# A change to a kernel

A Trainium2 kernel in Tile. Each change is traced through the code before it is run; then its result is given, and at the end why.

## The inputs

From the reference program:

~~~python
D_MODEL = 2048
BATCH = 1
SEQ = 256
DEPTH = 1
MEM_LEN = 256
MIX_W = D_MODEL
LRU_W = MIX_W // 4
LRU_BLOCKS = 4
LRU_CONV = 4
LRU_C = 8.0
ML_W = 3 * MIX_W // 8
ML_HEADS = 4
ML_DH = ML_W // ML_HEADS
ML_QKV_BLOCK = 4
ML_CONV = 4
ML_CHUNK = 128
MO_W = MIX_W - LRU_W - ML_W
MO_HEADS = 6
MO_DH = MO_W // MO_HEADS
MOBA_BLOCK = 256
MOBA_TOPK = 3
MOBA_Q_CHUNK = 16
XA_HEADS = 4
XA_DH = 128
XA_W = XA_HEADS * XA_DH
RMS_EPS = 1e-6
LN_EPS = 1e-5
NEG_INF = -1e30
SPLIT_SIZES = (LRU_W, LRU_W, ML_W, ML_W, ML_W, ML_HEADS, ML_HEADS, MO_W, MO_W, MO_W, MO_W)
IN_COLS = sum(SPLIT_SIZES)
SPLIT_POINTS = tuple(int(v) for v in np.cumsum(SPLIT_SIZES)[:-1])
kernel_name = "hybrid_lru_mlstm_moba_block"
~~~

The reference program's inputs, by name, type and shape:

~~~text
x: float32 [1, 256, 2048]
mem: float32 [1, 256, 2048]
mix_norm_g: float32 [1, 2048]
w_in: float32 [1, 2048, 6408]
lru_conv_w: float32 [1, 4, 512]
lru_conv_b: float32 [1, 512]
lru_wa: float32 [1, 4, 128, 128]
lru_ba: float32 [1, 512]
lru_wx: float32 [1, 4, 128, 128]
lru_bx: float32 [1, 512]
lru_lambda: float32 [1, 512]
ml_conv_w: float32 [1, 4, 768]
ml_conv_b: float32 [1, 768]
ml_wq: float32 [1, 192, 4, 4]
ml_wk: float32 [1, 192, 4, 4]
ml_wv: float32 [1, 192, 4, 4]
ml_bi: float32 [1, 4]
ml_bf: float32 [1, 4]
ml_norm_g: float32 [1, 768]
w_out: float32 [1, 2048, 2048]
xa_norm_g: float32 [1, 2048]
mem_norm_g: float32 [1, 2048]
xa_wq: float32 [1, 2048, 512]
xa_wkv: float32 [1, 2048, 1024]
xa_wo: float32 [1, 512, 2048]
final_norm_g: float32 [2048]
~~~

## The kernel

This version passes the check below.

~~~python
from collections import deque
from contextlib import ExitStack
import concourse.bass as bass
import concourse.tile as tile
from concourse import mybir
from concourse._compat import with_exitstack
from concourse.masks import make_identity
F32 = mybir.dt.float32
F32R = mybir.dt.float32r
AF = mybir.ActivationFunctionType
OP = mybir.AluOpType
AX = mybir.AxisListType
PSUM = bass.MemoryType.PSUM
T = 256
D = 2048
NK = D // 128
ML_DH = 192
RMS_EPS = 1e-6
LN_EPS = 1e-5
SLOPES = [0.25, 0.0625, 0.015625, 0.00390625, 0.5, 0.125]
DH_SCALE = 128 ** -0.5
ML_SCALE = ML_DH ** -0.5
O_LX, O_LZ, O_U, O_O, O_Z, O_IF, O_Q, O_K, O_V, O_MZ = (
    0, 512, 1024, 1792, 2560, 3328, 3336, 4104, 4872, 5640)
def _cols(*starts):
    return [(s, 128) for s in starts]
def _t(off, *tiles):
    return [off + 128 * i for i in tiles]
GROUPS = [
    ("lx", "w_in", "W", "x", _cols(*_t(O_LX, 0, 1, 2, 3))),
    ("u0", "w_in", "W", "x", _cols(*_t(O_U, 0, 1, 2, 3))),
    ("u1", "w_in", "W", "x", _cols(*_t(O_U, 4, 5), *_t(O_LZ, 0, 1))),
    ("o0", "w_in", "X", "x", [(O_O, 384), (O_IF, 8)]),
    ("o1", "w_in", "X", "x", [(O_O + 384, 384)]),
    ("q0", "w_in", "W", "x", _cols(*_t(O_LZ, 2, 3), *_t(O_Q, 0, 1))),
    ("q1", "w_in", "W", "x", _cols(*_t(O_Q, 2, 3, 4, 5))),
    ("k0", "w_in", "W", "x", _cols(*_t(O_K, 0, 1, 2, 3))),
    ("k1", "w_in", "W", "x", _cols(*_t(O_K, 4, 5), *_t(O_Z, 0, 1))),
    ("z0", "w_in", "W", "x", _cols(*_t(O_Z, 2, 3, 4, 5))),
    ("v0", "w_in", "X", "x", [(O_V, 384)]),
    ("v1", "w_in", "X", "x", [(O_V + 384, 384)]),
    ("z1", "w_in", "W", "x", _cols(*_t(O_MZ, 0, 1, 2, 3))),
    ("z2", "w_in", "W", "x", _cols(*_t(O_MZ, 4, 5))),
    ("out0", "w_out", "X", "y", [(0, 512)]),
    ("out1", "w_out", "X", "y", [(512, 512)]),
    ("out2", "w_out", "X", "y", [(1024, 512)]),
    ("out3", "w_out", "X", "y", [(1536, 512)]),
    ("ck", "xa_wkv", "W", "m", _cols(0, 128, 256, 384)),
    ("cq", "xa_wq", "W", "h", _cols(0, 128, 256, 384)),
    ("cv", "xa_wkv", "X", "m", [(512, 512)]),
    ("wo0", "xa_wo", "X", "c", [(0, 512)]),
    ("wo1", "xa_wo", "X", "c", [(512, 512)]),
    ("wo2", "xa_wo", "X", "c", [(1024, 512)]),
    ("wo3", "xa_wo", "X", "c", [(1536, 512)]),
]
VEC = [("mix_g", 16), ("xa_g", 16), ("mem_g", 16), ("cw", 16), ("cb", 4), ("ba", 4), ("bx", 4),
       ("lam", 4), ("mcw", 24), ("mcb", 6), ("ng", 6), ("wq", 24), ("wk", 96), ("wv", 24), ("bif", 8)]
VO = {}
_n = 0
for _name, _w in VEC:
    VO[_name] = _n
    _n += _w
NV = _n
def _chunks():
    out, off = [], 0
    for g, (name, mat, kind, act, cols) in enumerate(GROUPS):
        n = sum(c for _, c in cols)
        nk = 4 if mat == "xa_wo" else NK
        kc = 4 if n <= 256 else 2
        for j in range(nk // kc):
            out.append((g, j, kc, n, off))
            off += kc * 128 * n
    return out, off
CHUNKS, WS_SIZE = _chunks()
@with_exitstack
def kernel_body(ctx: ExitStack, tc: tile.TileContext, xT, memT, x, mem, ws, vec_d, lw_d, fg_d, out):
    nc = tc.nc
    V, S, P, G = nc.vector, nc.scalar, nc.tensor, nc.gpsimd
    cst = ctx.enter_context(tc.tile_pool(name="cst", bufs=1))
    acts = ctx.enter_context(tc.tile_pool(name="acts", bufs=8))
    wraw = ctx.enter_context(tc.tile_pool(name="wraw", bufs=4))
    whl = ctx.enter_context(tc.tile_pool(name="whl", bufs=6))
    wk = ctx.enter_context(tc.tile_pool(name="wk", bufs=1))
    bdp = ctx.enter_context(tc.tile_pool(name="bdp", bufs=2))
    sm = ctx.enter_context(tc.tile_pool(name="sm", bufs=1))
    accp = ctx.enter_context(tc.tile_pool(name="accp", bufs=4, space=PSUM))
    psp = ctx.enter_context(tc.tile_pool(name="psp", bufs=4, space=PSUM))
    ctx.enter_context(tc.manual_schedule())
    RAW_BUFS, SPLIT_AHEAD, WARM = 4, 4, 4
    nps = [0]
    def ps():
        nps[0] += 1
        return psp.tile([128, 512], F32, tag="ps", name=f"ps{nps[0]}")
    def big(tag, *shape):
        n = 1
        for s in shape:
            n *= s
        t = wk.tile([128, 1556], F32, tag=f"w{tag}", name=f"w{tag}")
        v = t[:, :n]
        if len(shape) == 2:
            v = v.rearrange("p (a b) -> p a b", a=shape[0])
        elif len(shape) == 3:
            v = v.rearrange("p (a b c) -> p a b c", a=shape[0], b=shape[1])
        return v
    def small(name, *shape):
        t = sm.tile([128, *shape], F32, name=name, tag=name)
        return t
    def tt(out, a, b, op):
        V.tensor_tensor(out, a, b, op)
    def stt(out, a, s, b, op0, op1):
        V.scalar_tensor_tensor(out, a, s, b, op0=op0, op1=op1)
    raw, hi_w, lo_w = {}, {}, {}
    vec = cst.tile([128, NV], F32, name="vec")
    def vc(name, i, n=1):
        return vec[:, VO[name] + i:VO[name] + i + n]
    def load(i, part=(0, 1)):
        if i >= len(CHUNKS):
            return
        g, j, kc, n, off = CHUNKS[i]
        if i not in raw:
            raw[i] = wraw.tile([128, 1024], F32, tag="raw", name=f"raw{i}")
        r = raw[i]
        if i < 2:
            for kk in part:
                nc.sync.dma_start(r[:, kk * n:kk * n + n], bass.AP(tensor=ws.tensor, offset=ws.offset + off + kk * n,
                                                                  ap=[[2 * n, 128], [1, n]]))
            return
        nc.sync.dma_start(r[:, :kc * n], bass.AP(tensor=ws.tensor, offset=ws.offset + off,
                                                 ap=[[kc * n, 128], [1, kc * n]]))
    def split(i, part=(0, 1)):
        if i >= len(CHUNKS):
            return
        g, j, kc, n, off = CHUNKS[i]
        r = raw[i]
        if i in hi_w:
            h, l = hi_w[i], lo_w[i]
        else:
            h = whl.tile([128, 1024], F32R, tag="wh", name=f"wh{i}")
            l = whl.tile([128, 1024], F32R, tag="wl", name=f"wl{i}")
        if i < 2:
            for kk in part:
                sl = slice(kk * n, (kk + 1) * n)
                S.activation(h[:, sl], r[:, sl], AF.Copy)
                tt(l[:, sl], r[:, sl], h[:, sl].bitcast(F32), OP.subtract)
        elif GROUPS[g][0] == "cq":
            for kk in range(2):
                sl = slice(kk * n, (kk + 1) * n)
                gk = vc("xa_g", 2 * j + kk)
                S.activation(h[:, sl], r[:, sl], AF.Copy, scale=gk)
                stt(l[:, sl], r[:, sl], gk, h[:, sl].bitcast(F32), OP.mult, OP.subtract)
        else:
            S.activation(h[:, :kc * n], r[:, :kc * n], AF.Copy)
            tt(l[:, :kc * n], r[:, :kc * n], h[:, :kc * n].bitcast(F32), OP.subtract)
        hi_w[i], lo_w[i] = h, l
    act_hi = {"x": [None] * 8, "y": [None] * 8, "m": [None] * 8, "h": [None] * 8, "c": [None] * 2}
    act_lo = {"x": [None] * 8, "y": [None] * 8, "m": [None] * 8, "h": [None] * 8, "c": [None] * 2}
    def act_pair(which, j):
        tag = "y" if which in "ym" else "x"
        h = acts.tile([128, 512], F32R, tag="h" + tag, name=f"ah_{which}{j}")
        l = acts.tile([128, 512], F32R, tag="l" + tag, name=f"al_{which}{j}")
        act_hi[which][j], act_lo[which][j] = h, l
        return h, l
    staged = {}
    def stage_load(which, src, j, part=(0, 2)):
        k0, k1 = part
        if j % 3 == 0 and k0 == 0:
            staged["big"] = big({"x": (5, 6, 7), "m": (5, 6, 9)}[which][j // 3], 3, 2, 256)
        t = staged["big"][:, j % 3]
        staged[which, j] = t
        nc.sync.dma_start(t[:, k0:k1], src[:, 2 * j + k0:2 * j + k1, :])
    def stage_split(which, gname, j, part=(0, 2)):
        t = staged[which, j]
        h, l = act_pair(which, j) if part[0] == 0 else (act_hi[which][j], act_lo[which][j])
        for kk in range(*part):
            sl = slice(kk * 256, kk * 256 + 256)
            gk = vc(gname, 2 * j + kk)
            if which == "x" and j < 2:
                V.tensor_scalar(h[:, sl], t[:, kk, :], gk, None, op0=OP.mult)
            else:
                S.activation(h[:, sl], t[:, kk, :], AF.Copy, scale=gk)
            stt(l[:, sl], t[:, kk, :], gk, h[:, sl].bitcast(F32), OP.mult, OP.subtract)
    def split_pair(which, j, src):
        h, l = act_pair(which, j)
        S.activation(h, src, AF.Copy)
        tt(l, src, h.bitcast(F32), OP.subtract)
    acc = {}
    def mm(i):
        g, j, kc, n, off = CHUNKS[i]
        name, mat, kind, act, cols = GROUPS[g]
        h, l = hi_w.pop(i), lo_w.pop(i)
        if j == 0:
            acc[g] = [accp.tile([128, 512], F32, tag="acc", name=f"acc_{name}{b}") for b in range(2)]
        a = acc[g]
        for kk in range(kc):
            k = kc * j + kk
            xh, xl = act_hi[act][k // 2], act_lo[act][k // 2]
            first, last, b = k == 0, k == NK - 1, k % 2 * 256
            if kind == "W":
                mv_h, mv_l = xh[:, b:b + 256], xl[:, b:b + 256]
                for m in range(n // 128):
                    o = a[m // 2][:, (m % 2) * 256:(m % 2) * 256 + 256]
                    sl = slice(kk * n + m * 128, kk * n + m * 128 + 128)
                    P.matmul(o, h[:, sl], mv_h, start=first and m % 2 == 0, stop=False, skip_group_check=True)
                    P.matmul(o, h[:, sl], mv_l, start=False, stop=False, skip_group_check=True)
                    if i:
                        P.matmul(o, l[:, sl], mv_h, start=False, stop=last, skip_group_check=True)
                for m in range(n // 128 if i == 0 else 0):
                    o = a[m // 2][:, (m % 2) * 256:(m % 2) * 256 + 256]
                    sl = slice(kk * n + m * 128, kk * n + m * 128 + 128)
                    P.matmul(o, l[:, sl], mv_h, start=False, stop=False, skip_group_check=True)
            else:
                mh, ml = h[:, kk * n:kk * n + n], l[:, kk * n:kk * n + n]
                for t in range(2):
                    if name == "cv" and j == 7:
                        continue
                    o = a[t][:, :n]
                    sl = slice(b + t * 128, b + t * 128 + 128)
                    P.matmul(o, xh[:, sl], mh, start=first, stop=False)
                    P.matmul(o, xh[:, sl], ml, start=False, stop=False)
                    P.matmul(o, xl[:, sl], mh, start=False, stop=last)
        if name == "cv" and j == 7:
            for t in range(2):
                for kk in range(2):
                    sl = slice(kk * 256 + t * 128, kk * 256 + t * 128 + 128)
                    P.matmul(a[t], xh[:, sl], h[:, kk * n:kk * n + n], start=False, stop=False)
                    P.matmul(a[t], xh[:, sl], l[:, kk * n:kk * n + n], start=False, stop=False)
                    P.matmul(a[t], xl[:, sl], h[:, kk * n:kk * n + n], start=False, stop=kk == 1)
    warm = small("warm", 2)
    V.memset(warm, 0.0)
    S.activation(warm, warm, AF.Copy)
    load(0, (0,))
    stage_load("x", xT, 0, (0, 1))
    nc.scalar.dma_start(vec, vec_d)
    stage_load("x", xT, 0, (1, 2))
    load(0, (1,))
    for j in range(1, 3):
        stage_load("x", xT, j)
        load(j)
    ones = cst.tile([128, 256], F32, name="ones")
    V.memset(ones, 1.0)
    p = ps()
    for _ in range(WARM):
        P.matmul(p[:, :256], ones[:, :128], ones, start=True, stop=True)
    ident = cst.tile([128, 128], F32, name="ident")
    make_identity(nc, ident)
    lw = big(9, 8, 128)
    def iota_dist(tile_ap, base):
        n = tile_ap.shape[-1]
        G.iota(tile_ap, pattern=[[-1, n]], base=base, channel_multiplier=1, allow_small_or_imprecise_dtypes=True)
        G.affine_select(tile_ap, tile_ap, pattern=[[-1, n]], compare_op=OP.is_ge, fill=1e32, base=base,
                        channel_multiplier=1)
    dmask = cst.tile([128, 32, 4], F32, name="dmask")
    bd = {}
    def expand(name, blk):
        t = bdp.tile([128, 6, 128], F32, name=f"bd_{name}", tag="bd")
        bd[name] = t
        for c in range(6):
            G.tensor_tensor(t[:, c, :].rearrange("p (b o) -> p b o", o=4), dmask,
                            blk(c)[:, None, :].to_broadcast([128, 32, 4]), OP.mult)
    def late_consts():
        G.memset(dmask, 1.0)
        G.affine_select(dmask, dmask, pattern=[[-4, 32], [0, 4]], compare_op=OP.is_ge, fill=0.0, base=0,
                        channel_multiplier=1)
        G.affine_select(dmask, dmask, pattern=[[4, 32], [0, 4]], compare_op=OP.is_ge, fill=0.0, base=3,
                        channel_multiplier=-1)
        qk, tmp = small("wqk", 6, 4), small("wqk_t", 6, 4)
        wq = vc("wq", 0, 24).rearrange("p (c o) -> p c o", o=4)
        wk_ = vc("wk", 0, 96).rearrange("p (c d o) -> p c d o", d=4, o=4)
        for o in range(4):
            dst = tmp if o else qk
            G.tensor_tensor(dst, wk_[:, :, :, o], wq[:, :, o:o + 1].to_broadcast([128, 6, 4]), OP.mult)
            if o:
                G.tensor_tensor(qk, qk, tmp, OP.add)
        expand("qk", lambda c: qk[:, c, :])
        expand("v", lambda c: vc("wv", 4 * c, 4))
    half = small("half", 8)
    V.memset(half, -0.5)
    def rstd_of(out_t, ssq, n, eps):
        V.tensor_scalar(out_t, ssq, 1.0 / n, eps, op0=OP.mult, op1=OP.add)
        w = out_t.shape[-1]
        G.tensor_tensor(out_t, out_t, half[:, :w], OP.pow)
    def log1p(out_t, e, name):
        n = e.shape[-1]
        s, q, s2 = small(name + "_s", n), small(name + "_q", n), small(name + "_s2", n)
        V.tensor_scalar(q, e, 2.0, None, op0=OP.add)
        V.reciprocal(q, q)
        tt(s, e, q, OP.mult)
        tt(s2, s, s, OP.mult)
        V.tensor_scalar(q, s2, 1.0 / 15.0, None, op0=OP.mult)
        for c in (13, 11, 9, 7, 5, 3):
            stt(q, q, 1.0 / c, s2, OP.add, OP.mult)
        stt(q, q, 1.0, s, OP.add, OP.mult)
        V.tensor_scalar(out_t, q, 2.0, None, op0=OP.mult)
    sp8, nsp8 = small("sp8", 4), small("nsp8", 4)
    def softplus_lam():
        lam = vc("lam", 0, 4)
        e, m = small("sp_e", 4), small("sp_m", 4)
        stt(e, lam, -1.0, lam, OP.mult, OP.max)
        S.activation(e, e, AF.Exp, scale=-1.0)
        log1p(sp8, e, "sp")
        V.tensor_scalar(m, lam, -1.0, 0.0, op0=OP.mult, op1=OP.max)
        tt(sp8, sp8, m, OP.add)
        V.tensor_scalar(sp8, sp8, 8.0, None, op0=OP.mult)
        V.tensor_scalar(nsp8, sp8, -1.0, None, op0=OP.mult)
    rstd = {}
    rrow = {}
    sq = {}
    def square(which, j):
        t = staged[which, j]
        if j == 0:
            sq[which] = small("mask", 512)
            S.activation(sq[which], t.rearrange("p a b -> p (a b)"), AF.Square)
        else:
            q = small("yt", 512)
            S.activation(q, t.rearrange("p a b -> p (a b)"), AF.Square)
            G.tensor_tensor(sq[which], sq[which], q, OP.add)
        if j == 7:
            G.tensor_tensor(sq[which][:, :256], sq[which][:, :256], sq[which][:, 256:], OP.add)
    def stats(which):
        p = ps()
        for t in range(2):
            P.matmul(p[:, t:t + 1], sq[which][:, t * 128:t * 128 + 128], ones[:, 0:1], start=True, stop=True)
        r = small(f"rstd_{which}", 2)
        rstd[which] = r
        rstd_of(r, p[:, 0:2], D, RMS_EPS)
        d = small("yt", 512)[:, :256].rearrange("p (a b) -> p a b", a=2)
        for t in range(2):
            V.tensor_scalar(d[:, t, :], ident, r[:, t:t + 1], None, op0=OP.mult)
        yield
        p = ps()
        P.matmul(p[:, :256], ones[:, :128], d.rearrange("p a b -> p (a b)"), start=True, stop=True)
        rr = small("rrow", 256)
        rrow[which] = rr
        S.activation(rr, p[:, :256], AF.Copy)
    def rb(which):
        return rrow[which][:, None, :].to_broadcast([128, 2, 256])
    def bank(a, b):
        return a[b].rearrange("p (a b) -> p a b", a=2)
    L = {}
    def lru_evac(a):
        xp = big(1, 4, 259)
        L["xp"] = xp
        V.memset(xp[:, :, 0:3], 0.0)
        for b in range(2):
            tt(xp[:, 2 * b:2 * b + 2, 3:259], bank(a, b), rb("x"), OP.mult)
        yield
    def lru_core():
        xp = L["xp"]
        xc = big(2, 4, 256)
        for c in range(4):
            S.activation(xc[:, c, :], xp[:, c, 0:256], AF.Identity, scale=vc("cw", 4 * c), bias=vc("cb", c))
            for j in range(1, 4):
                stt(xc[:, c, :], xp[:, c, j:j + 256], vc("cw", 4 * c + j), xc[:, c, :], OP.mult, OP.add)
            yield
        r, ig = big(3, 4, 256), big(4, 4, 256)
        for c in range(4):
            p = ps()
            P.matmul(p[:, :256], lw[:, c, :], xc[:, c, :], start=True, stop=True)
            P.matmul(p[:, 256:], lw[:, 4 + c, :], xc[:, c, :], start=True, stop=True)
            S.activation(r[:, c, :], p[:, :256], AF.Sigmoid, bias=vc("ba", c))
            S.activation(ig[:, c, :], p[:, 256:], AF.Sigmoid, bias=vc("bx", c))
            if c % 2:
                yield
        aa, th = big(5, 4, 256), big(6, 4, 256)
        for c in range(4):
            S.activation(aa[:, c, :], r[:, c, :], AF.Exp, scale=nsp8[:, c:c + 1])
            S.activation(th[:, c, :], r[:, c, :], AF.Tanh, scale=sp8[:, c:c + 1])
            if c % 2:
                yield
        tt(r, aa, aa, OP.mult)
        yield
        stt(th, r, 1.0, th, OP.add, OP.mult)
        yield
        S.activation(th, th, AF.Sqrt)
        tt(ig, ig, xc, OP.mult)
        yield
        tt(ig, th, ig, OP.mult)
        yield
        for c in range(4):
            V.tensor_tensor_scan(r[:, c, :], aa[:, c, :], ig[:, c, :], 0.0, op0=OP.mult, op1=OP.add)
        L["h"] = r
        yield
    def silu_evac(dst, a, b):
        tt(dst, bank(a, b), rb("x"), OP.mult)
        S.activation(dst, dst, AF.Silu)
    def lru_z(a, b, c):
        if c == 0:
            L["sz"] = big(1, 4, 256)
        silu_evac(L["sz"][:, c:c + 2, :], a, b)
        yield
    def lru_y():
        for j in range(2):
            yt = small("yt", 512)
            tt(yt, L["h"][:, 2 * j:2 * j + 2, :].rearrange("p a b -> p (a b)"),
               L["sz"][:, 2 * j:2 * j + 2, :].rearrange("p a b -> p (a b)"), OP.mult)
            split_pair("y", j, yt)
            yield
    M = {}
    def u_evac(a, b, c):
        if c == 0:
            M["u"] = big(7, 6, 259)
            V.memset(M["u"][:, :, 0:3], 0.0)
        tt(M["u"][:, c:c + 2, 3:259], bank(a, b), rb("x"), OP.mult)
        yield
    def ml_conv():
        u, uc = M["u"], big(8, 6, 256)
        M["uc"] = uc
        for c in range(6):
            S.activation(uc[:, c, :], u[:, c, 0:256], AF.Identity, scale=vc("mcw", 4 * c), bias=vc("mcb", c))
            for j in range(1, 4):
                stt(uc[:, c, :], u[:, c, j:j + 256], vc("mcw", 4 * c + j), uc[:, c, :], OP.mult, OP.add)
            yield
        for c in range(0, 6, 2):
            S.activation(uc[:, c:c + 2, :], uc[:, c:c + 2, :], AF.Silu)
        yield HARD
        yield HARD
    def o_evac(a, part):
        if part == 0:
            M["o"] = big(9, 2, 768)
            M["if"] = small("if", 2, 8)
            for t in range(2):
                stt(M["if"][:, t, :], a[t][:, 384:392], rstd["x"][:, t:t + 1], vc("bif", 0, 8), OP.mult, OP.add)
        for t in range(2):
            S.activation(M["o"][:, t, part * 384:part * 384 + 384], a[t][:, :384], AF.Sigmoid,
                         scale=rstd["x"][:, t:t + 1])
        yield
    def ml_gates():
        iff = M["if"]
        lf, e = small("lf", 8), small("lf_e", 8)
        f = iff[:, :, 4:8]
        e3 = e.rearrange("p (a b) -> p a b", a=2)
        lf3 = lf.rearrange("p (a b) -> p a b", a=2)
        stt(e3, f, -1.0, f, OP.mult, OP.max)
        S.activation(e, e, AF.Exp, scale=-1.0)
        log1p(lf, e, "lf")
        stt(lf3, f, 0.0, lf3, OP.min, OP.subtract)
        cmask = small("mask", 512)[:, :384]
        M["mask"] = cmask
        G.memset(cmask, 0.0)
        for sl, n in ((slice(0, 256), 256), (slice(256, 384), 128)):
            G.affine_select(cmask[:, sl], cmask[:, sl], pattern=[[1, n]], compare_op=OP.is_ge, fill=-1e30, base=0,
                            channel_multiplier=-1)
        w = big(6, 6, 256)[:4]
        sel = w[:, 4:6, :].rearrange("p a (b c) -> p (a b) c", b=2)
        M["sel"] = sel
        G.memset(sel, 1.0)
        for h in range(4):
            G.affine_select(sel[:, h, :], sel[:, h, :], pattern=[[0, 128]], compare_op=OP.is_equal, fill=0.0,
                            base=-h, channel_multiplier=1)
        yield HARD
        yield HARD
        p = ps()
        for t in range(2):
            P.transpose(p[:4, t * 128:t * 128 + 128], lf3[:, t, :], ident)
            P.transpose(p[:4, 256 + t * 128:256 + t * 128 + 128], iff[:, t, 0:4], ident)
        cb, av, cm, ncm = (w[:, i, :] for i in range(4))
        V.tensor_tensor_scan(cb, ones[:4, :], p[:4, 0:256], 0.0, op0=OP.mult, op1=OP.add)
        tt(av, p[:4, 256:512], cb, OP.subtract)
        V.tensor_tensor_scan(cm, ones[:4, :], av, 0.0, op0=OP.mult, op1=OP.max)
        V.tensor_scalar(ncm, cm, -1.0, None, op0=OP.mult)
        tt(cb, ncm, cb, OP.subtract)
        M["ncm"] = ncm
        yield HARD
        p = ps()
        for t in range(2):
            P.transpose(p[:, t * 8:t * 8 + 4], av[:, t * 128:t * 128 + 128], ident[:4, :4])
            P.transpose(p[:, t * 8 + 4:t * 8 + 8], cb[:, t * 128:t * 128 + 128], ident[:4, :4])
        p3 = p[:, :16].rearrange("p (a b) -> p a b", a=2)
        acol, enb = small("acol", 2, 4), small("enb", 2, 4)
        V.tensor_copy(acol, p3[:, :, 0:4])
        S.activation(enb, p3[:, :, 4:8], AF.Exp)
        M["acol"], M["enb"] = acol, enb
        yield HARD
    def ml_qkv():
        u, uc = M["u"], M["uc"]
        qT, v = big(2, 6, 256), big(4, 2, 4, 193)
        M["q"], M["v"] = qT, v
        V.memset(v[:, :, :, 192:193], 1.0)
        for c in range(0, 6, 2):
            p = ps()
            for cc in range(2):
                P.matmul(p[:, cc * 256:cc * 256 + 256], bd["qk"][:, c + cc, :], uc[:, c + cc, :], start=True, stop=True)
            S.activation(qT[:, c:c + 2, :], p.rearrange("p (a b) -> p a b", a=2), AF.Copy, scale=ML_SCALE)
            yield
        for t in range(2):
            for hp in range(2):
                p = ps()
                for c in range(3):
                    P.matmul(p[:, c * 128:c * 128 + 128], u[:, 3 * hp + c, 3 + t * 128:3 + t * 128 + 128],
                             bd["v"][:, 3 * hp + c, :], start=True, stop=True)
                S.activation(v[:, t, 2 * hp:2 * hp + 2, 0:192], p[:, :384].rearrange("p (a b) -> p a b", a=2), AF.Copy)
            yield
    FULL = [0, 2, 3, 5]
    HALF = [(1, 0), (1, 64), (4, 0), (4, 64)]
    def ml_heads():
        qT, kT, v = M["q"], M["uc"], M["v"]
        acol, ncm, cmask = M["acol"], M["ncm"], M["mask"]
        hh = big(3, 2, 768)
        M["h"] = hh
        E, Sp, PT, ND = {}, {}, {}, {}
        def scores(h):
            pn = ps()
            P.matmul(pn[:, :256], M["sel"][:, h, :], ncm, start=True, stop=True)
            e = small(f"mo_l{h % 3}", 384)
            E[h] = e
            stt(e[:, :256], pn[:, :256], acol[:, 0, h:h + 1], cmask[:, :256], OP.add, OP.add)
            stt(e[:, 256:], pn[:, 128:256], acol[:, 1, h:h + 1], cmask[:, 256:], OP.add, OP.add)
            S.activation(e, e, AF.Exp)
            p = ps()
            f, (hf, b) = FULL[h], HALF[h]
            for sl, s0, j0 in ((slice(0, 256), 0, 0), (slice(256, 384), 128, 128)):
                P.matmul(p[:, sl], kT[:, f, s0:s0 + 128], qT[:, f, j0:256], start=True, stop=False)
                P.matmul(p[:, sl], kT[b:b + 64, hf, s0:s0 + 128], qT[b:b + 64, hf, j0:256], start=False, stop=True)
            tt(e, p[:, :384], e, OP.mult)
        def values(h):
            e = E[h]
            for t in range(2):
                if h % 2 == 0:
                    ND[t] = ps()
                o = ND[t][:, (h % 2) * 193:(h % 2) * 193 + 193]
                P.matmul(o, e[:, t * 128:t * 128 + 128], v[:, 0, h, :], start=True, stop=t == 0)
                if t:
                    P.matmul(o, e[:, 256:384], v[:, 1, h, :], start=False, stop=True)
        def outputs(hp):
            for t in range(2):
                nd = ND[t][:, :386].rearrange("p (a b) -> p a b", a=2)
                rd = small("ml_rd", 2)
                tt(rd, nd[:, :, 192], M["enb"][:, t, 2 * hp:2 * hp + 2], OP.max)
                stt(rd, nd[:, :, 192], -1.0, rd, OP.mult, OP.max)
                V.reciprocal(rd, rd)
                for hh_ in range(2):
                    h = 2 * hp + hh_
                    sl = slice(h * 192, h * 192 + 192)
                    stt(hh[:, t, sl], nd[:, hh_, 0:192], rd[:, hh_:hh_ + 1], M["o"][:, t, sl], OP.mult, OP.mult)
        for n in range(6):
            if n < 4:
                scores(n)
            yield
            if 1 <= n <= 4:
                values(n - 1)
            yield
            if n in (2, 4):
                outputs(n // 2 - 1)
            yield
    def ml_norm():
        hh = M["h"]
        mv, rs = small("ml_mv", 8, 2), small("ml_rs", 8)
        for t in range(2):
            for h in range(4):
                st = small("ml_st", 6)
                V.bn_stats(st, hh[:, t, h * 192:h * 192 + 192])
                V.bn_aggr(mv[:, 4 * t + h, :], st)
            yield
        V.tensor_scalar(rs, mv[:, :, 1], LN_EPS, None, op0=OP.add)
        G.tensor_tensor(rs, rs, half[:, :8], OP.pow)
        yield
        for t in range(2):
            for h in range(4):
                sl = slice(h * 192, h * 192 + 192)
                i = 4 * t + h
                V.tensor_scalar(hh[:, t, sl], hh[:, t, sl], mv[:, i, 0:1], rs[:, i:i + 1], op0=OP.subtract, op1=OP.mult)
            yield
        hT = big(8, 6, 256)
        M["hT"] = hT
        for c in range(0, 6, 2):
            p = ps()
            for cc in range(2):
                for t in range(2):
                    P.transpose(p[:, cc * 256 + t * 128:cc * 256 + t * 128 + 128],
                                hh[:, t, (c + cc) * 128:(c + cc) * 128 + 128], ident)
            for cc in range(2):
                S.activation(hT[:, c + cc, :], p[:, cc * 256:cc * 256 + 256], AF.Copy, scale=vc("ng", c + cc))
            yield
    def ml_z(a, b, c):
        if c == 0:
            M["sz"] = big(6, 6, 256)
        silu_evac(M["sz"][:, c:c + 2, :], a, b)
        yield
    def ml_y():
        src, sz = M["hT"], M["sz"]
        for j in range(3):
            yt = small("yt", 512)
            tt(yt, src[:, 2 * j:2 * j + 2, :].rearrange("p a b -> p (a b)"),
               sz[:, 2 * j:2 * j + 2, :].rearrange("p a b -> p (a b)"), OP.mult)
            split_pair("y", 2 + j, yt)
            yield
    B = {}
    def qk_evac(which, tag, a, b, c):
        if c == 0:
            B[which] = big(tag, 6, 256)
        tt(B[which][:, c:c + 2, :], bank(a, b), rb("x"), OP.mult)
        yield
    def v_evac(a, part):
        if part == 0:
            B["v"] = big(9, 2, 768)
        for t in range(2):
            S.activation(B["v"][:, t, part * 384:part * 384 + 384], a[t][:, :384], AF.Copy, scale=rstd["x"][:, t:t + 1])
        yield
    def mo_heads():
        q, k, v = B["q"], B["k"], B["v"]
        dist = small("mask", 512)[:, :384]
        iota_dist(dist[:, :128], 0)
        iota_dist(dist[:, 128:], 128)
        oT = big(1, 6, 256)
        B["o"] = oT
        Lg, PT = {}, {}
        def scores(h):
            p = ps()
            P.matmul(p[:, 0:128], q[:, h, 0:128], k[:, h, 0:128], start=True, stop=True)
            P.matmul(p[:, 128:384], q[:, h, 128:256], k[:, h, :], start=True, stop=True)
            l = small(f"mo_l{h % 3}", 384)
            Lg[h] = l
            stt(l, dist, -SLOPES[h] / DH_SCALE, p[:, :384], OP.mult, OP.add)
            mx, sm_ = small(f"mo_mx{h % 3}", 2), small(f"mo_sm{h % 3}", 2)
            V.reduce_max(mx[:, 0:1], l[:, 0:128], axis=AX.X)
            V.reduce_max(mx[:, 1:2], l[:, 128:384], axis=AX.X)
            V.tensor_scalar(mx, mx, -DH_SCALE, None, op0=OP.mult)
            for t, sl in ((0, slice(0, 128)), (1, slice(128, 384))):
                S.activation(l[:, sl], l[:, sl], AF.Exp, scale=DH_SCALE, bias=mx[:, t:t + 1], accum_out=sm_[:, t:t + 1])
            V.reciprocal(sm_, sm_)
            for t, sl in ((0, slice(0, 128)), (1, slice(128, 384))):
                V.tensor_scalar(l[:, sl], l[:, sl], sm_[:, t:t + 1], None, op0=OP.mult)
        def transposes(h):
            l = Lg[h]
            p = ps()
            for i in range(3):
                P.transpose(p[:, i * 128:i * 128 + 128], l[:, i * 128:i * 128 + 128], ident)
            pt = small(f"mo_p{h % 3}", 384)
            PT[h] = pt
            S.activation(pt, p[:, :384], AF.Copy)
        def values(h):
            pt = PT[h]
            p = ps()
            vs = slice(h * 128, h * 128 + 128)
            P.matmul(p[:, 0:256], v[:, 0, vs], pt[:, 0:256], start=True, stop=False, skip_group_check=True)
            P.matmul(p[:, 128:256], v[:, 1, vs], pt[:, 256:384], start=False, stop=True, skip_group_check=True)
            V.tensor_copy(oT[:, h, :], p[:, 0:256])
        for n in range(10):
            if n >= 4:
                values(n - 4)
            if 2 <= n <= 7:
                transposes(n - 2)
            if n < 6:
                scores(n)
            yield
    def mo_z(a, b, c):
        if c == 0:
            B["sz"] = big(2, 6, 256)
        silu_evac(B["sz"][:, c:c + 2, :], a, b)
        yield
    def mo_y(j0, j1):
        for j in range(j0, j1):
            yt = small("yt", 512)
            tt(yt, B["o"][:, 2 * j:2 * j + 2, :].rearrange("p a b -> p (a b)"),
               B["sz"][:, 2 * j:2 * j + 2, :].rearrange("p a b -> p (a b)"), OP.mult)
            split_pair("y", 5 + j, yt)
            yield
    X1 = {}
    XT_TAGS = (3, 4, 7, 8)
    ssq1 = small("ssq1", 2, 4)
    def x1_load(g):
        X1[g] = big(XT_TAGS[g], 2, 512)
        nc.sync.dma_start(X1[g], bass.AP(tensor=x.tensor, offset=x.offset + g * 512,
                                         ap=[[D, 128], [128 * D, 2], [1, 512]]))
        yield
    def x1_evac(a, g):
        t1 = X1[g]
        for t in range(2):
            tt(t1[:, t, :], a[t], t1[:, t, :], OP.add)
            junk = small("yt", 512)
            S.activation(junk, t1[:, t, :], AF.Square, accum_out=ssq1[:, t, g:g + 1])
        yield
        for j in range(2):
            p = ps()
            for kk in range(2):
                for t in range(2):
                    P.transpose(p[:, kk * 256 + t * 128:kk * 256 + t * 128 + 128],
                                t1[:, t, (2 * j + kk) * 128:(2 * j + kk) * 128 + 128], ident)
            split_pair("h", 2 * g + j, p)
            yield
    def x1_rstd():
        r = small("rstd_1", 2)
        rstd["1"] = r
        V.reduce_sum(r, ssq1, axis=AX.X)
        rstd_of(r, r, D, RMS_EPS)
        yield
    C = {}
    def ck_evac(a):
        C["k"] = big(1, 4, 256)
        for b in range(2):
            tt(C["k"][:, 2 * b:2 * b + 2, :], bank(a, b), rb("m"), OP.mult)
        yield
    def cq_evac(a):
        qT = big(2, 4, 256)
        for b in range(2):
            S.activation(qT[:, 2 * b:2 * b + 2, :], bank(a, b), AF.Copy)
        sc, nsc = small("ca_sc", 2), small("ca_nsc", 2)
        V.tensor_scalar(sc, rstd["1"], DH_SCALE, None, op0=OP.mult)
        V.tensor_scalar(nsc, rstd["1"], -DH_SCALE, None, op0=OP.mult)
        yield
        pr = [big(6, 4, 256), big(9, 4, 256)]
        for t in range(2):
            mx, sm_ = small(f"ca_mx{t}", 4), small(f"ca_sm{t}", 4)
            for hp in range(2):
                p = ps()
                for hh_ in range(2):
                    h = 2 * hp + hh_
                    P.matmul(p[:, hh_ * 256:hh_ * 256 + 256], qT[:, h, t * 128:t * 128 + 128], C["k"][:, h, :],
                             start=True, stop=True)
                V.reduce_max(mx[:, 2 * hp:2 * hp + 2], p.rearrange("p (a b) -> p a b", a=2), axis=AX.X)
                V.tensor_scalar(mx[:, 2 * hp:2 * hp + 2], mx[:, 2 * hp:2 * hp + 2], nsc[:, t:t + 1], None, op0=OP.mult)
                for hh_ in range(2):
                    h = 2 * hp + hh_
                    S.activation(pr[t][:, h, :], p[:, hh_ * 256:hh_ * 256 + 256], AF.Exp, scale=sc[:, t:t + 1],
                                 bias=mx[:, h:h + 1], accum_out=sm_[:, h:h + 1])
            V.reciprocal(sm_, sm_)
            for h in range(4):
                V.tensor_scalar(pr[t][:, h, :], pr[t][:, h, :], sm_[:, h:h + 1], None, op0=OP.mult)
            yield
        C["pT"] = [big(2, 4, 2, 128), big(5, 4, 2, 128)]
        for t in range(2):
            for hp in range(2):
                p = ps()
                for i in range(4):
                    h, m = 2 * hp + i // 2, i % 2
                    P.transpose(p[:, i * 128:i * 128 + 128], pr[t][:, h, m * 128:m * 128 + 128], ident)
                S.activation(C["pT"][t][:, 2 * hp:2 * hp + 2, :, :].rearrange("p a b c -> p (a b c)"), p, AF.Copy)
            yield
    def cv_out(a):
        v = [wk.tile([128, 512], F32, tag=f"w{i}", name=f"cv{i}") for i in (6, 1)]
        S.activation(v[0], a[0], AF.Copy, scale=rstd["m"][:, 0:1])
        V.tensor_scalar(v[1], a[1], rstd["m"][:, 1:2], None, op0=OP.mult)
        C["oh"], C["ol"] = [], []
        pv = [ps(), ps()]
        for t in range(2):
            for h in range(4):
                P.matmul(pv[t][:, h * 128:h * 128 + 128], v[0][:, h * 128:h * 128 + 128], C["pT"][t][:, h, 0, :],
                         start=h == 0, stop=False, skip_group_check=True)
        for t in range(2):
            p = pv[t]
            for h in range(4):
                P.matmul(p[:, h * 128:h * 128 + 128], v[1][:, h * 128:h * 128 + 128], C["pT"][t][:, h, 1, :],
                         start=False, stop=True, skip_group_check=True)
            oh, ol = act_pair("c", t)
            S.activation(oh, p, AF.Copy)
            tt(ol, p, oh.bitcast(F32), OP.subtract)
            C["oh"].append(oh)
            C["ol"].append(ol)
    ssq2 = small("ssq2", 2, 5)
    fgt = []
    XG = {}
    def fg_load(tags):
        for i, tag in enumerate(tags):
            t = big(tag, 1024)
            fgt.append(t)
            nc.sync.dma_start(t, bass.AP(tensor=fg_d.tensor, offset=fg_d.offset + i * 1024, ap=[[0, 128], [1, 1024]]))
    def wo_unit(first, g, t, parts=1):
        w = 512 // parts
        xg = acts.tile([128, 512], F32, tag="hy", name=f"xg{g}{t}")
        XG[g, t] = xg
        for c in range(parts):
            p = ps()[:, :w]
            for h in range(4):
                i = first + 2 * g + h // 2
                hw, lw_ = hi_w[i], lo_w[i]
                sl, n = slice(h * 128, h * 128 + 128), (h % 2) * 512 + c * w
                P.matmul(p, C["oh"][t][:, sl], hw[:, n:n + w], start=h == 0, stop=False)
                P.matmul(p, C["oh"][t][:, sl], lw_[:, n:n + w], start=False, stop=False)
                P.matmul(p, C["ol"][t][:, sl], hw[:, n:n + w], start=False, stop=h == 3)
            cs = slice(c * w, c * w + w)
            x1 = X1[g][:, t, cs]
            tt(x1, p, x1, OP.add)
            S.activation(p, x1, AF.Square, accum_out=ssq2[:, t, g + c:g + c + 1])
            if g == 3 and c == parts - 1:
                part = small(f"rstd_2{t}", 1)
                V.reduce_sum(part, ssq2[:, t, 0:g + c], axis=AX.X)
                V.tensor_scalar(part, part, 1.0 / D, RMS_EPS, op0=OP.mult, op1=OP.add)
                rstd[f"2{t}"] = part
            gc = (g % 2) * 512 + c * w
            tt(xg[:, cs], x1, fgt[g // 2][:, gc:gc + w], OP.mult)
    def final(t):
        r = rstd[f"2{t}"]
        stt(r, ssq2[:, t, 3 + t:4 + t], 1.0 / D, r, OP.mult, OP.add)
        G.tensor_tensor(r, r, half[:, :1], OP.pow)
        for g in range(4):
            x1 = XG[g, t]
            if g % 2:
                S.activation(x1, x1, AF.Copy, scale=r)
                nc.sync.dma_start(out[t * 128:t * 128 + 128, g * 512:g * 512 + 512], x1)
            else:
                V.tensor_scalar(x1, x1, r, None, op0=OP.mult)
                nc.sync.dma_start(out[t * 128:t * 128 + 128, g * 512:g * 512 + 512], x1)
    queue = deque()
    def bg(*gens):
        queue.extend(gens)
    def urgent(*gens):
        for g in reversed(gens):
            queue.appendleft(g)
    HARD = True
    def step(n=1):
        while queue and n > 0:
            try:
                if next(queue[0]):
                    return
                n -= 1
            except StopIteration:
                queue.popleft()
    def drain():
        while queue:
            step()
    def idle(n):
        for _ in range(n):
            yield
    def mem_stats():
        for j in range(10):
            if j < 8:
                stage_load("m", memT, j)
            if j >= 2:
                square("m", j - 2)
            yield
        yield from idle(2)
        yield from stats("m")
    def call(f, *args):
        f(*args)
        return
        yield
    def done(name, a):
        if name == "lx":
            bg(idle(4), stats("x"), lru_evac(a), call(softplus_lam), lru_core())
        elif name == "u0":
            urgent(u_evac(a, 0, 0), u_evac(a, 1, 2))
        elif name == "u1":
            urgent(u_evac(a, 0, 4), lru_z(a, 1, 0))
            bg(ml_conv(), ml_qkv())
        elif name == "o0":
            urgent(o_evac(a, 0))
            bg(ml_gates())
        elif name == "o1":
            urgent(o_evac(a, 1))
        elif name == "q0":
            urgent(lru_z(a, 0, 2), qk_evac("q", 7, a, 1, 0))
            bg(lru_y(), ml_heads())
        elif name == "q1":
            urgent(qk_evac("q", 7, a, 0, 2), qk_evac("q", 7, a, 1, 4))
        elif name == "k0":
            urgent(qk_evac("k", 5, a, 0, 0), qk_evac("k", 5, a, 1, 2))
            bg(ml_norm())
        elif name == "k1":
            urgent(qk_evac("k", 5, a, 0, 4), ml_z(a, 1, 0))
        elif name == "v0":
            urgent(v_evac(a, 0))
        elif name == "v1":
            urgent(v_evac(a, 1))
            bg(mo_heads())
        elif name == "z0":
            urgent(ml_z(a, 0, 2), ml_z(a, 1, 4))
            bg(ml_y())
        elif name == "z1":
            urgent(mo_z(a, 0, 0), mo_z(a, 1, 2))
            bg(mo_y(0, 2))
        elif name == "z2":
            urgent(mo_z(a, 0, 4))
            bg(mo_y(2, 3), x1_load(0), x1_load(1), x1_load(2), x1_load(3), mem_stats())
        elif name.startswith("out"):
            g = int(name[3])
            urgent(x1_evac(a, g))
            if g == 3:
                bg(x1_rstd())
        elif name == "ck":
            urgent(ck_evac(a))
        elif name == "cq":
            urgent(cq_evac(a))
        elif name == "cv":
            C["acc"] = a
    first_wo = next(i for i, c in enumerate(CHUNKS) if GROUPS[c[0]][0] == "wo0")
    NS = first_wo
    for j in range(2):
        for kk in range(2):
            stage_split("x", "mix_g", j, (kk, kk + 1))
            split(j, (kk,))
    for j in range(3, 8):
        stage_load("x", xT, j)
        if j < 6:
            load(j)
    nl, nsx, nsp, nsq = 6, 2, 2, 0
    for i in range(NS):
        while nsx < 8 and nsx <= i + 2:
            stage_split("x", "mix_g", nsx)
            nsx += 1
        while nsp <= min(i + SPLIT_AHEAD, max(i + 2, 2 * i - 2)):
            split(nsp)
            nsp += 1
            while nl < nsp + RAW_BUFS:
                load(nl)
                nl += 1
        mm(i)
        if i == 0:
            late_consts()
        if i == 3:
            nc.sync.dma_start(lw, lw_d)
        while nsq < 8 and nsq < i - 1:
            square("x", nsq)
            nsq += 1
        g, j, kc = CHUNKS[i][:3]
        if GROUPS[g][0] == "out3":
            stage_split("m", "mem_g", j)
        if (j + 1) * kc == NK:
            done(GROUPS[g][0], acc.pop(g))
        step()
    drain()
    cv_out(C["acc"])
    fg_load((1, 9))
    while nsp < first_wo + 6:
        split(nsp)
        nsp += 1
        load(nl)
        nl += 1
    wo_unit(first_wo, 0, 0)
    wo_unit(first_wo, 0, 1)
    while nsp < len(CHUNKS):
        split(nsp)
        nsp += 1
    for g in range(1, 4):
        wo_unit(first_wo, g, 0)
    final(0)
    for g in range(1, 4):
        wo_unit(first_wo, g, 1, 2 if g == 3 else 1)
    final(1)
def kernel(**inputs):
    import numpy as np
    import concourse.bacc as bacc
    from concourse.bass_utils import run_bass_kernel_spmd
    a = {k: np.asarray(v) for k, v in inputs.items()}
    x, mem = a["x"][0], a["mem"][0]
    def tok_t(m):
        return np.ascontiguousarray(m.T.reshape(NK, 128, T).transpose(1, 0, 2))
    mats = {k: a[k][0] for k in ("w_in", "w_out", "xa_wq", "xa_wkv", "xa_wo")}
    parts = []
    for name, mat, kind, act, cols in GROUPS:
        w = np.concatenate([mats[mat][:, s:s + c] for s, c in cols], axis=1)
        n = w.shape[1]
        w = w.reshape(-1, 4 if n <= 256 else 2, 128, n).transpose(0, 2, 1, 3)
        parts.append(w.reshape(-1))
    ws = np.concatenate(parts)
    def col(v):
        return v.reshape(-1, 128).T
    def taps(w):
        return w.T.reshape(-1, 128, 4).transpose(1, 0, 2).reshape(128, -1)
    def blocks(w):
        return w.reshape(6, 128, 4).transpose(1, 0, 2).reshape(128, 24)
    vec = np.concatenate([
        col(a["mix_norm_g"][0]), col(a["xa_norm_g"][0]), col(a["mem_norm_g"][0]),
        taps(a["lru_conv_w"][0]), col(a["lru_conv_b"][0]), col(a["lru_ba"][0]), col(a["lru_bx"][0]),
        col(a["lru_lambda"][0]), taps(a["ml_conv_w"][0]), col(a["ml_conv_b"][0]), col(a["ml_norm_g"][0]),
        blocks(a["ml_wq"][0]),
        np.repeat(a["ml_wk"][0].reshape(6, 32, 16), 4, axis=1).transpose(1, 0, 2).reshape(128, 96),
        blocks(a["ml_wv"][0]),
        np.tile(np.concatenate([a["ml_bi"][0], a["ml_bf"][0]])[None, :], (128, 1))], axis=1)
    lw = np.concatenate([a["lru_wa"][0], a["lru_wx"][0]], axis=0).transpose(1, 0, 2)
    arrays = {"xT": tok_t(x), "memT": tok_t(mem), "x": x, "mem": mem, "ws": ws, "vec": vec, "lw": lw,
              "fg": a["final_norm_g"]}
    arrays = {k: np.ascontiguousarray(v) for k, v in arrays.items()}
    nc = bacc.Bacc("TRN2", target_bir_lowering=False, num_devices=1)
    aps = [nc.dram_tensor(k, v.shape, F32, kind="ExternalInput").ap() for k, v in arrays.items()]
    out = nc.dram_tensor("out", (T, D), F32, kind="ExternalOutput").ap()
    with tile.TileContext(nc) as tc:
        kernel_body(tc, *aps, out)
    r = run_bass_kernel_spmd(nc, [arrays], core_ids=[0])
    return r.results[0]["out"].reshape(1, T, D)
~~~

## The check

Each version is built for the chip and then run in the instruction-level simulator with its race detector on. The run must end, and the outputs must be finite and agree with the reference within bounds. A version can fail by a data race, a semaphore race, a deadlock, NaN or inf, wrong values, a read of memory that it has not written, or a refusal by the build. The simulator fills memory that was never written with NaN and refuses most reads of bytes that still belong to an earlier tile. Tile gives a tile its slot at its first write; tiles of one tag take their slots in the order in which the code first writes them, while other ready work may be reordered; a deadlock over slots is found when the kernel is built. The race detector takes semaphore waits and drains, with what follows from them, as order. Queue order serves between TensorE's matmuls and transposes, except in the row-tile case below; on another engine it does not order a compute instruction's write after an earlier compute instruction's read, whatever the distance. It also counts as data races, when nothing orders them, two engines on one PSUM bank and 32-partition quadrant, reads included; two matmuls from different row tiles of one tiling mode into one bank and quadrant; and two Pool instructions in which different Q7 cores both read or both write the same 16 partitions, the cores being counted from each operand's start partition. A wait on an engine's compute instruction covers its earlier compute instructions. Most reads of SBUF or PSUM bytes last written under another tensor's name are refused, padding included.

## Change 1, to the kernel above

~~~diff
--- before.py
+++ after.py
@@ -83,6 +83,7 @@
     wk = ctx.enter_context(tc.tile_pool(name="wk", bufs=1))
     bdp = ctx.enter_context(tc.tile_pool(name="bdp", bufs=2))
     sm = ctx.enter_context(tc.tile_pool(name="sm", bufs=1))
+    selp = ctx.enter_context(tc.tile_pool(name="selp", bufs=1))
     accp = ctx.enter_context(tc.tile_pool(name="accp", bufs=4, space=PSUM))
     psp = ctx.enter_context(tc.tile_pool(name="psp", bufs=4, space=PSUM))
     ctx.enter_context(tc.manual_schedule())
@@ -440,13 +441,17 @@
         for sl, n in ((slice(0, 256), 256), (slice(256, 384), 128)):
             G.affine_select(cmask[:, sl], cmask[:, sl], pattern=[[1, n]], compare_op=OP.is_ge, fill=-1e30, base=0,
                             channel_multiplier=-1)
-        w = big(6, 6, 256)[:4]
-        sel = w[:, 4:6, :].rearrange("p a (b c) -> p (a b) c", b=2)
+        w = big(6, 4, 256)[:4]
+        sel = selp.tile([128, 4, 128], F32R, name="sel")
+        ones_r = ones[:, :128]
         M["sel"] = sel
-        G.memset(sel, 1.0)
         for h in range(4):
-            G.affine_select(sel[:, h, :], sel[:, h, :], pattern=[[0, 128]], compare_op=OP.is_equal, fill=0.0,
+            G.affine_select(sel[:, h, :], ones_r, pattern=[[0, 128]], compare_op=OP.is_equal, fill=0.0,
                             base=-h, channel_multiplier=1)
+        nrow = [selp.tile([128, 256], F32R, name=f"nrow{i}") for i in range(2)]
+        for r in nrow:
+            G.memset(r.bitcast(F32), 0.0)
+        M["nrow"] = nrow
         yield HARD
         yield HARD
         p = ps()
@@ -459,7 +464,9 @@
         V.tensor_tensor_scan(cm, ones[:4, :], av, 0.0, op0=OP.mult, op1=OP.max)
         V.tensor_scalar(ncm, cm, -1.0, None, op0=OP.mult)
         tt(cb, ncm, cb, OP.subtract)
-        M["ncm"] = ncm
+        nh, nl = (r[:4, :] for r in M["nrow"])
+        V.tensor_copy(nh, ncm)
+        tt(nl, ncm, nh.bitcast(F32), OP.subtract)
         yield HARD
         p = ps()
         for t in range(2):
@@ -473,14 +480,25 @@
         yield HARD
     def ml_qkv():
         u, uc = M["u"], M["uc"]
-        qT, v = big(2, 6, 256), big(4, 2, 4, 193)
+        qT, v = big(2, 4, 256), big(4, 2, 4, 193)
         M["q"], M["v"] = qT, v
+        qh = selp.tile([128, 4, 256], F32, name="qh")
+        M["qh"] = qh
+        for i in range(4):
+            G.memset(qh[64 - 64 * (i % 2):128 - 64 * (i % 2), i, :], 0.0)
         V.memset(v[:, :, :, 192:193], 1.0)
         for c in range(0, 6, 2):
             p = ps()
             for cc in range(2):
                 P.matmul(p[:, cc * 256:cc * 256 + 256], bd["qk"][:, c + cc, :], uc[:, c + cc, :], start=True, stop=True)
-            S.activation(qT[:, c:c + 2, :], p.rearrange("p (a b) -> p a b", a=2), AF.Copy, scale=ML_SCALE)
+            for cc in range(2):
+                pc = p[:, cc * 256:cc * 256 + 256]
+                if c + cc in (1, 4):
+                    for i in range(2):
+                        r = slice(64 * i, 64 * i + 64)
+                        S.activation(M["qh"][r, (c + cc) // 3 * 2 + i, :], pc[r], AF.Copy, scale=ML_SCALE)
+                else:
+                    S.activation(qT[:, (c + cc) // 2 + (c + cc) // 5, :], pc, AF.Copy, scale=ML_SCALE)
             yield
         for t in range(2):
             for hp in range(2):
@@ -491,26 +509,27 @@
                 S.activation(v[:, t, 2 * hp:2 * hp + 2, 0:192], p[:, :384].rearrange("p (a b) -> p a b", a=2), AF.Copy)
             yield
     FULL = [0, 2, 3, 5]
-    HALF = [(1, 0), (1, 64), (4, 0), (4, 64)]
+    HALF = [1, 1, 4, 4]
     def ml_heads():
-        qT, kT, v = M["q"], M["uc"], M["v"]
-        acol, ncm, cmask = M["acol"], M["ncm"], M["mask"]
+        qT, qh, kT, v = M["q"], M["qh"], M["uc"], M["v"]
+        acol, cmask = M["acol"], M["mask"]
         hh = big(3, 2, 768)
         M["h"] = hh
         E, Sp, PT, ND = {}, {}, {}, {}
         def scores(h):
             pn = ps()
-            P.matmul(pn[:, :256], M["sel"][:, h, :], ncm, start=True, stop=True)
+            for i in range(2):
+                P.matmul(pn[:, :256], M["sel"][:, h, :], M["nrow"][i], start=i == 0, stop=i == 1)
             e = small(f"mo_l{h % 3}", 384)
             E[h] = e
             stt(e[:, :256], pn[:, :256], acol[:, 0, h:h + 1], cmask[:, :256], OP.add, OP.add)
             stt(e[:, 256:], pn[:, 128:256], acol[:, 1, h:h + 1], cmask[:, 256:], OP.add, OP.add)
             S.activation(e, e, AF.Exp)
             p = ps()
-            f, (hf, b) = FULL[h], HALF[h]
+            f, hf = FULL[h], HALF[h]
             for sl, s0, j0 in ((slice(0, 256), 0, 0), (slice(256, 384), 128, 128)):
-                P.matmul(p[:, sl], kT[:, f, s0:s0 + 128], qT[:, f, j0:256], start=True, stop=False)
-                P.matmul(p[:, sl], kT[b:b + 64, hf, s0:s0 + 128], qT[b:b + 64, hf, j0:256], start=False, stop=True)
+                P.matmul(p[:, sl], kT[:, f, s0:s0 + 128], qT[:, h, j0:256], start=True, stop=False)
+                P.matmul(p[:, sl], kT[:, hf, s0:s0 + 128], qh[:, h, j0:256], start=False, stop=True)
             tt(e, p[:, :384], e, OP.mult)
         def values(h):
             e = E[h]
@@ -960,7 +979,7 @@
     arrays = {"xT": tok_t(x), "memT": tok_t(mem), "x": x, "mem": mem, "ws": ws, "vec": vec, "lw": lw,
               "fg": a["final_norm_g"]}
     arrays = {k: np.ascontiguousarray(v) for k, v in arrays.items()}
-    nc = bacc.Bacc("TRN2", target_bir_lowering=False, num_devices=1)
+    nc = bacc.Bacc("TRN2", target_bir_lowering=False, num_devices=1, dynamic_dma_scratch_size=2048)
     aps = [nc.dram_tensor(k, v.shape, F32, kind="ExternalInput").ap() for k, v in arrays.items()]
     out = nc.dram_tensor("out", (T, D), F32, kind="ExternalOutput").ap()
     with tile.TileContext(nc) as tc:
~~~

### Trace

1. The hunks, in order.
   - A new pool `selp`, `bufs=1`, in SBUF.
   - `ml_gates`: `w` becomes `big(6, 4, 256)[:4]`. `sel` becomes an F32R tile [128,4,128] in `selp`, filled from `ones`. Two F32R tiles `nrow0` and `nrow1` are zeroed by Pool.
   - `ml_gates`, later: `ncm` is split into `nh` and `nl`, rows 0 to 3 of the `nrow` tiles.
   - `ml_qkv`: `qT` shrinks to `big(2, 4, 256)`. A tile `qh` [128,4,256] takes channels 1 and 4, and the evacuation becomes per channel.
   - `ml_heads`: `HALF` becomes a list of channels. `scores` uses two F32R matmuls for `pn`, then `qT[:, h, ...]` and `qh[:, h, ...]`.
   - `Bacc` gets `dynamic_dma_scratch_size=2048`.

2. Space. `selp` adds 2048 (`sel`) + 2 × 1024 (`nrow`) + 4096 (`qh`) = 8192 bytes.
   - Old total: `cst` 268×4 + 1024 + 512 + 512 = 3120; `acts` 4×8×2048 = 65536; `wraw` 16384; `whl` 49152; `wk` 9×6224 = 56016; `bdp` 6144; `sm` 2048 + 2048 + 1024 + 6×1536 + about 1000 = about 15300. The sum is about 211,650.
   - With `selp` it is about 219,850. The Trainium skill's SBUF page gives 224 KiB active, less a DMA scratch of 16 KiB by default. With 2048 bytes of scratch, 229376 − 2048 = 227328 remain, so the sum fits. That scratch serves descriptors for DMAs issued from GpSimd, and every `dma_start` here is on `nc.sync` or `nc.scalar`.

3. `w` in `ml_gates`. The slices `w[:, i, :]` for i = 0..3 are `cb`, `av`, `cm`, `ncm`, so four rows of 256 suffice. Rows 4 and 5 held `sel`, which has moved. Tag `w6` is next taken by `ml_z`'s `big(6, 6, 256)`; the last reads of `w` now come in `ml_gates`, earlier than before. This closes.

4. `sel`. Is every byte written? `G.affine_select(sel[:, h, :], ones_r, ...)` runs for h = 0..3 over all 128 partitions. It keeps 1.0 where p − h = 0 and fills 0.0 elsewhere, and both values are exact in F32R. The input `ones` was written by `V.memset(ones, 1.0)` at the start. SBUF operands are legal on Pool.

5. `nrow`. `G.memset(r.bitcast(F32), 0.0)` covers all 128 rows, then `V.tensor_copy(nh, ncm)` and `tt(nl, ncm, nh.bitcast(F32), OP.subtract)` write rows 0 to 3. Could rows 4 to 127 hold NaN? They hold zero and meet zeros of `sel`. Pool then Vector writes on the same tile are a tracked dependency. The names `nrow0` and `nrow1` differ. Whether a builder check minds a plain F32 memset under an F32R operand is not in the printed lines.
   The local `nl` is assigned inside `ml_gates`, so the outer load counter is untouched.

6. `qh`. The memsets are `qh[64 - 64 * (i % 2):128 - 64 * (i % 2), i, :]`: slots 0 and 2 zero rows 64..127, slots 1 and 3 zero rows 0..63. The activations for c + cc = 1 write slots 0 (rows 0..63) and 1 (rows 64..127); for 4, 4 // 3 × 2 = 2, so slots 2 and 3 likewise. All 128 × 4 × 256 elements get written, and the halves match the former `HALF` pairs. The matmul over 128 rows adds zeros for the other half, where `kT` is finite. This closes.

7. `qT`. The write is `qT[:, (c + cc) // 2 + (c + cc) // 5, :]` for channels other than 1 and 4. By hand:
   - channel 0: 0 // 2 + 0 // 5 = 0
   - channel 2: 1 + 0 = 1
   - channel 3: 3 // 2 = 1, 3 // 5 = 0, so 1
   - channel 5: 2 + 1 = 3

   Is there any other write that reaches slot 2? The loop `for c in range(0, 6, 2)` visits channels 0..5 once each, channels 1 and 4 go to `qh`, and no memset of `qT` exists. Slot 2 (bytes 2048..3071 of the tag `w2` tile) is therefore never written under this tile, and slot 1 is written twice, ending with channel 3.

8. Readers of `qT`. `scores(h)` runs for h = 0..3 with `qT[:, h, j0:256]`. `FULL = [0, 2, 3, 5]` gives `kT` channels.
   - h = 0 reads slot 0, channel 0: right.
   - h = 1 reads slot 1, which holds channel 3 while `kT` is channel 2: finite but wrong.
   - h = 2 reads slot 2 with `j0 = 0`, 256 columns on 128 partitions: never written by this tile.
   - h = 3 reads slot 3, channel 5: right.

   What lies in slot 2? Tag `w2` was last used by `xc = big(2, 4, 256)` in `lru_core`, whose 4 × 256 floats cover the same bytes. Those bytes still belong to the earlier tile, and the check refuses such a read.

9. Does order or timing alter it? The `qT` tile gets its slot at channel 0's write, after `xc` is done, and is read by `scores(2)` in `ml_heads`, queued behind `ml_qkv`. No schedule supplies a writer for slot 2.

10. The remaining places. `pn` uses one accumulation group in one bank, `start=i == 0` then `stop=i == 1`. The score group uses disjoint columns of `p`, each closed before the next starts. All the new matmuls contract over 128 rows from partition 0, so the former row-tile offset of 64 is gone. No new race shows.

11. Weighing. The read of slot 2 in `scores(2)` is certain on every schedule and stops the run before outputs can be compared, so it is reported ahead of the wrong scores of head 1. A builder refusal over the F32R operands is possible but not shown by the printed lines. The forecast is a refused read of bytes that `qT` never wrote.

Verdict before the run: it reads memory that it has not written, or goes out of bounds (chance of passing: 3 in 100).

### Result

The version read memory that it had not written, or went out of bounds.

~~~text
RuntimeError: Attempt to read data for sbuf tensor w2_1454 (id: 206) accessed memory that's potentially conflicting with
  - w2_726 (line 99, id: 115)
~~~

## Trying a fix

Steps 7 to 9 found this: `w2_1454` is `qT`, read in unwritten slot 2; `w2_726` is likely `xc`. Writes need the order of `FULL`. Separately, `qh` memsets from partition 64 put Q7 cores 0 to 3 where full-width Pool writes use cores 4 to 7.

~~~diff
--- before.py
+++ after.py
@@ -485,6 +485,5 @@
         qh = selp.tile([128, 4, 256], F32, name="qh")
         M["qh"] = qh
-        for i in range(4):
-            G.memset(qh[64 - 64 * (i % 2):128 - 64 * (i % 2), i, :], 0.0)
+        G.memset(qh, 0.0)
         V.memset(v[:, :, :, 192:193], 1.0)
         for c in range(0, 6, 2):
@@ -499,5 +498,5 @@
                         S.activation(M["qh"][r, (c + cc) // 3 * 2 + i, :], pc[r], AF.Copy, scale=ML_SCALE)
                 else:
-                    S.activation(qT[:, (c + cc) // 2 + (c + cc) // 5, :], pc, AF.Copy, scale=ML_SCALE)
+                    S.activation(qT[:, FULL.index(c + cc), :], pc, AF.Copy, scale=ML_SCALE)
             yield
         for t in range(2):
~~~

`FULL.index` sends channels 0, 2, 3, 5 to slots 0, 1, 2, 3, so every slot is written and matches its `kT` channel, head 1 included. The whole-tile memset starts at partition 0, and the later half writes to `qh` wait for it as tracked dependencies. Space stays near 219,850 of 227,328 bytes. What remains is a race or a precision miss in the F32R `nrow` product that the stopped run hid; both look unlikely. Chance of passing: 86 in 100.

The patched version passed the check.

The run confirms that, with both hunks in, all four slots of `qT` are filled and the outputs agree; nothing was run on a chip. The index hunk cures the fault. `G.memset(qh, 0.0)` was not tested alone, so its need is not proven: no message showed a race between Q7 cores. It zeroes all of `qh`, including the halves written afterwards, so those activations must wait for it, which is order the fault did not need.

## Why change 1 failed

The rule that decides the case is the check's: most reads of bytes that still belong to an earlier tile are refused, this matmul's read of `qT` among them, and a tile owns only what has been written under its own name.

Before the change, `qT` had six channels. `qT[:, c:c + 2, :]` wrote all of them in pairs, and the readers used the channel number itself, so no index had to be packed. The smaller tile needs the slot order that `FULL[h]` gives the reader.

A chip would be harmed, by the code's own arithmetic (not run): head 2 would multiply left-over bytes, likely `xc` values, and head 1 would pair channel 3 of `qT` with channel 2 of `kT`.

The trace in hindsight. The forecast of the trace was right. Steps 7 and 8 decided it, the first by running the index for 0, 2, 3 and 5, the second by following slot 2 to its reader.

Step 5 left open whether a builder check minds the F32 memset under an F32R operand. The run reached a simulator read, so the build accepted it, and the patched version keeps those lines. That the space fits is settled the same way. Step 8's second fault, on head 1, is absent from the patched version, since `FULL.index(2)` is 1 and `FULL.index(3)` is 2.

The start partitions of the `qh` memsets were not weighed in the trace. The patched version starts at partition 0, so its pass does not show whether the former memsets would have been reported.

To carry over. When a change packs selected channels into a smaller tile through an index formula, evaluate the formula for every channel and check that it hits each slot once, in the order in which the reader's table expects them.
